# A change to a kernel

A Trainium2 kernel in raw Bass. Each change is traced through the code before it is run; then its result is given, and at the end why.

## The inputs

From the reference program:

~~~python
D_MODEL = 1024
BATCH = 1
SEQ = 2048
DEPTH = 1
MIX_WIDTH = D_MODEL
GLA_HEADS = 4
GLA_DV = (MIX_WIDTH // 2) // GLA_HEADS
GLA_DK = GLA_DV // 2
GLA_GATE_RANK = 16
GLA_GATE_NORM = 16.0
GLA_CHUNK = 16
RET_HEADS = 4
RET_DK = (MIX_WIDTH // 2) // RET_HEADS
RET_DV = RET_DK
RET_CHUNK = 128
ROPE_BASE = 10000.0
N_EXPERTS = 32
TOP_K = 4
D_EXPERT = D_MODEL
SWIGLU_LIMIT = 7.0
SWIGLU_ALPHA = 1.702
EPS = 1e-6
GLA_QK = GLA_HEADS * GLA_DK
GLA_VW = GLA_HEADS * GLA_DV
RET_QK = RET_HEADS * RET_DK
RET_VW = RET_HEADS * RET_DV
MIX_IN = 2 * GLA_QK + 2 * GLA_VW + GLA_GATE_RANK + 2 * RET_QK + 2 * RET_VW
kernel_name = 'hymba_gla_retnet_moe_adaln'
_drawn_inputs = setup_inputs
def setup_inputs(seed: int = 0) -> dict:
    key = jax.random.key(seed)
    ks = jax.random.split(key, 24)
    f32 = jnp.float32
    L, D, E, F = DEPTH, D_MODEL, N_EXPERTS, D_EXPERT
    nrm = lambda k, shape, fan: jax.random.normal(k, shape, f32) * (fan ** -0.5)
    x = jax.random.normal(ks[0], (BATCH, SEQ, D), f32)
    c = jax.random.normal(ks[1], (BATCH, D), f32)
    positions = (jnp.arange(SEQ, dtype=jnp.int32)[None, :]
                 + jax.random.randint(ks[2], (BATCH, 1), 0, 1024, dtype=jnp.int32))
    return {
        'x': x,
        'c': c,
        'positions': positions,
        'w_ada': nrm(ks[3], (L, D, 6 * D), D),
        'b_ada': 0.02 * jax.random.normal(ks[4], (L, 6 * D), f32),
        'norm1': 1.0 + 0.05 * jax.random.normal(ks[5], (L, D), f32),
        'w_in': nrm(ks[6], (L, D, MIX_IN), D),
        'w_gk2': nrm(ks[7], (L, GLA_GATE_RANK, GLA_QK), GLA_GATE_RANK),
        'b_gk': 0.1 * jax.random.normal(ks[8], (L, GLA_QK), f32),
        'gla_onorm': 1.0 + 0.05 * jax.random.normal(ks[9], (L, GLA_DV), f32),
        'ret_onorm': 1.0 + 0.05 * jax.random.normal(ks[10], (L, RET_DV), f32),
        'w_out': nrm(ks[11], (L, MIX_WIDTH, D), MIX_WIDTH),
        'norm2': 1.0 + 0.05 * jax.random.normal(ks[12], (L, D), f32),
        'w_router': nrm(ks[13], (L, D, E), D),
        'b_router': 0.01 * jax.random.normal(ks[14], (L, E), f32),
        'w_gu': nrm(ks[15], (L, E, D, 2 * F), D),
        'b_gu': 0.02 * jax.random.normal(ks[16], (L, E, 2 * F), f32),
        'w_down': nrm(ks[17], (L, E, F, D), F),
        'b_down': 0.02 * jax.random.normal(ks[18], (L, E, D), f32),
        'norm_f': 1.0 + 0.05 * jax.random.normal(ks[19], (D,), f32),
    }
def setup_inputs(seed=0):
    import zlib
    import numpy as np
    out = dict(_drawn_inputs(seed))
    spreads = {}
    factors = {'b_router': 2.673, 'b_gu': 6.905, 'b_down': 8.0}
    for name, (base, spread) in spreads.items():
        noise = np.random.default_rng([zlib.crc32(name.encode()), seed]).standard_normal(out[name].shape)
        drawn = base * np.exp(spread * noise) if base else spread * noise
        out[name] = __import__('jax').numpy.asarray(drawn.astype(out[name].dtype))
    for name, factor in factors.items():
        out[name] = (out[name] * factor).astype(out[name].dtype)
    return out
~~~

## The kernel

This version passes the check below. Parts that the changes do not touch are left out, as marked.

~~~python
from contextlib import ExitStack
import numpy as np
import concourse.bass as bass
from concourse import mybir
P = 128
F32 = mybir.dt.float32
F32R = mybir.dt.float32r
I32 = mybir.dt.int32
ALU = mybir.AluOpType
ACT = mybir.ActivationFunctionType
AX_X = mybir.AxisListType.X
D = 1024
S = 2048
NT = S // P
KD = D // P
N = 512
EPS = 1e-6
GH, GDK, GDV, RANK = 4, 64, 128, 16
RH, RDK = 4, 128
# ... lines 20 to 27 left out
E = 32
TOPK = 4
GT = 3
HALF, HR = GT, P // 2
# ... lines 32 to 36 left out
PIECES = 4
SK = KD // PIECES
RAW = 2 * PIECES
FIELDS = 7
LIMIT = 7.0
# ... lines 42 to 44 left out
class Kit:
    def __init__(self, nc, ctx, phase):
        self.nc, self.ctx, self.phase, self.signals = nc, ctx, phase, []
    def sb(self, name, shape, dt=F32):
        return self.ctx.enter_context(self.nc.sbuf_tensor(f"{self.phase}_{name}", shape, dt))
# ... lines 50 to 54 left out
    def sems(self, names):
        return [self.sem(n) for n in names.split()]
# ... lines 57 to 59 left out
class Steps:
    def __init__(self, eng, sem, per_turn=0):
        self.eng, self.sem, self.per_turn, self.base, self.n = eng, sem, per_turn, 0, 0
    def turn(self, i):
        self.base, self.n = i * self.per_turn, 0
    def __call__(self, ins, wait=True):
        ins.then_inc(self.sem, 1)
# ... lines 67 to 124 left out
    at, n = {}, 0
    for name, a in parts.items():
        at[name] = (n, a.shape[1])
# ... lines 128 to 131 left out
GAMMA_TILE = [float(np.exp(P * np.log(1.0 - 2.0 ** (-5.0 - h)))) for h in range(RH)]
def phase_modulation(nc, k, A, keep):
# ... lines 134 to 143 left out
    HALF = RDK // 2
# ... lines 145 to 147 left out
    acc = k.ps("acc", [P, 2, N])
    turned = k.ps("turned", [P, N])
    pos_in, pos_ready, pos_turned, angle_step, angle_ready, sin_done = k.sems(
# ... lines 151 to 156 left out
    c_in, b_in, const_in, exp_done, dve_step, row_ready, row_turned = k.sems(
        "c_in b_in const_in exp_done dve_step row_ready row_turned")
    silu_ready, acc_full, acc_read, scale_ready = k.sems("silu_ready acc_full acc_read scale_ready")
    zero_set, ssq_done, root_done = k.sems("zero_set ssq_done root_done")
# ... lines 161 to 165 left out
    with nc.Block() as block:
# ... lines 167 to 175 left out
        def _(act):
# ... lines 177 to 183 left out
            act.dma_start(b[:], row(A["b_ada"][:, 0:2 * D])).then_inc(b_in, 16)
# ... lines 185 to 189 left out
            nc.scalar.activation(rs[:], ssq[:], ACT.Sqrt, scale=1.0 / D, bias=keep["const"]("eps")).then_inc(root_done, 1)
# ... lines 191 to 196 left out
        def _(pool):
# ... lines 198 to 207 left out
            pool.dma_start(keep["h2"][S:ROWS, :].rearrange("r (a n) -> r a n", n=P),
                           zeros.to_broadcast([P, D // P, P])).then_inc(zero_out, 16)
# ... lines 210 to 213 left out
        def _(dve):
# ... lines 215 to 225 left out
            def evacuate(n):
# ... lines 227 to 231 left out
                nc.vector.tensor_tensor(out[:, cols], acc[:, n % 2], b[:, n * N:(n + 1) * N], ALU.add).then_inc(acc_read, 1)
# ... lines 233 to 274 left out
def phase_projection(nc, k, A, keep):
# ... lines 276 to 292 left out
    MODS, PIECES = 4, 2
# ... lines 294 to 297 left out
    piece_used, mod_full, mod_b_in, mod_ready, mod_out = k.sems("piece_used mod_full mod_b_in mod_ready mod_out")
    post_step, post_done = k.sems("post_step post_done")
# ... lines 300 to 302 left out
    acc = k.ps("acc", [P, 2, N])
    racc = k.ps("racc", [P, N])
    sq_done, dve_step, h_ready, t_done, hi_done, lo_done = k.sems(
        "sq_done dve_step h_ready t_done hi_done lo_done")
    whi_done, wlo_done, mm_done, acc_read, r_done, r_read, rank_in, rank_set, rhi_done, rlo_done = k.sems(
# ... lines 308 to 313 left out
    with nc.Block() as block:
# ... lines 315 to 362 left out
        def _(act):
# ... lines 364 to 373 left out
            def square(half, i):
# ... lines 375 to 379 left out
                nc.scalar.activation(rs[:, i % 2:i % 2 + 1], ssq[:, i % 2:i % 2 + 1], ACT.Sqrt, scale=1.0 / D,
                                     bias=keep["const"]("eps")).then_inc(sq_done, 1)
# ... lines 382 to 387 left out
            def evacuate(half, c, i):
                act.wait_ge(mm_done, (half * NC_IN + c) * HT + i + 2)
                act.wait_ge(out_done[i % 2], ((half * NC_IN + c) * (HT // 2) + i // 2 + 1) * 16)
                if c in (C_Q, C_K):
                    scale = keep["xi_zeta"][:, 0:RH] if c == C_Q else keep["xi_zeta"][:, RH:2 * RH]
                    for h in range(RH):
                        cols = slice(h * RDK, (h + 1) * RDK)
                        ins = nc.scalar.activation(stage[:, i % 2, cols], acc[:, i % 2, cols], ACT.Identity,
                                                   scale=scale[:, h:h + 1])
                    ins.then_inc(acc_read, 1)
# ... lines 398 to 429 left out
        def _(sp):
            with sp.Fori(0, 2) as half:
                for c in range(NC_IN):
# ... lines 433 to 439 left out
                    for b in range(2 if c == 0 else 0):
                        sp.wait_ge(r_read, half * 2 + b + 2)
                        sp.dma_start(keep["glr"][:, bass.ds((half * 2 + b) * N, N)], glr_stage[:]).then_inc(glr_out, 16)
# ... lines 443 to 446 left out
        def _(dve):
# ... lines 448 to 475 left out
            for half in range(2):
# ... lines 477 to 487 left out
                def mod_piece(m, s):
                    q = m * KD + s
                    dve.wait_ge(piece_in[s % PIECES], ((half * MODS + m) * (KD // PIECES) + s // PIECES + 1) * 16)
                    if s == 0:
                        ins = nc.vector.tensor_scalar(mod_sum[:], w_ada[:, 0], keep["silu"][:, 0:1], None, ALU.mult)
                    else:
                        dve.wait_ge(piece_used, half * MODS * KD + q)
                        ins = nc.vector.scalar_tensor_tensor(out=mod_sum[:], in0=w_ada[:, s % PIECES],
                                                             scalar=keep["silu"][:, s:s + 1], in1=mod_sum[:],
                                                             op0=ALU.mult, op1=ALU.add)
                    ins.then_inc(piece_used, 1)
# ... lines 499 to 589 left out
def phase_mixer(nc, k, A, keep):
# ... lines 591 to 604 left out
    w_out_in, g1_in, w_gated, w_hi_done, w_lo_done = k.sems("w_out_in g1_in w_gated w_hi_done w_lo_done")
# ... lines 606 to 617 left out
    R = k.sb("ret_state", [P, RH, RDK])
# ... lines 619 to 624 left out
    glr_in, glr_set, setup_dma, pool_set, wait_carrier = k.sems("glr_in glr_set setup_dma pool_set wait_carrier")
# ... lines 626 to 632 left out
        at, width = CONST_AT[name]
# ... lines 634 to 638 left out
    with nc.Block() as block:
        @block.sync
        def _(sp):
# ... lines 642 to 649 left out
            def load_early(t, u):
# ... lines 651 to 653 left out
                sp.dma_start(early[:, u, 0:N], proj_t[:, bass.ds(t, 1), 0:N]).then_inc(early_in[u], 16)
                sp.dma_start(early[:, u, N:3 * N], proj_t[:, bass.ds(t, 1), C_RQ:C_RQ + 2 * N]).then_inc(early_in[u], 16)
            def load_values(t, u):
# ... lines 657 to 659 left out
                sp.dma_start(late[:, u, GV:GV + N], proj_t[:, bass.ds(t, 1), C_GV:C_GV + N]).then_inc(values_in[u], 16)
                sp.dma_start(late[:, u, RK:RK + 2 * N], proj_t[:, bass.ds(t, 1), C_RK:C_RK + 2 * N]).then_inc(values_in[u], 16)
            def load_gates(t, u):
                sp.wait_ge(ev["out"], t + 1)
                sp.sem_inc(wait_carrier, 1)
                sp.dma_start(late[:, u, GG:GG + N], proj_t[:, bass.ds(t, 1), C_GG:C_GG + N]).then_inc(gates_in[u], 16)
                sp.dma_start(late[:, u, RG:RG + N], proj_t[:, bass.ds(t, 1), C_RG:C_RG + N]).then_inc(gates_in[u], 16)
            def store(t, u):
                sp.wait_ge(ev["out"], t + 3)
                sp.sem_inc(wait_carrier, 1)
                sp.dma_start(o_t[:, bass.ds(t + 1, 1)], o_out[:, u]).then_inc(o_done[u], 16)
# ... lines 671 to 696 left out
        def _(pool):
# ... lines 698 to 703 left out
            def low_rank(t):
                pool.wait_ge(ev["z"], t + 2)
                nc.gpsimd.tensor_copy(glr[:], glr_t[:, bass.ds(t * P, P)]).then_inc(ev["glr"], 1)
            def k_up(t, u, j):
                pool.wait_ge(early_in[u], (j + 1) * 32)
                pool.wait_ge(ev["exps"], t + 3)
                pool.wait_ge(ev["gu"], t + 1)
                nc.gpsimd.tensor_tensor(kup[:, u], early[:, u, C_GK:C_GK + GH * GDK], eb[:, u, 2 * P:4 * P],
                                        ALU.mult).then_inc(ev["kup"], 1)
            def gate_weights(u, j):
# ... lines 714 to 717 left out
                nc.gpsimd.tensor_tensor(at, at, g1[:, bass.ds(c, 1)], ALU.mult).then_inc(w_gated, 1)
# ... lines 719 to 732 left out
        def _(act):
            load_ln_exp(nc)
            def logs(t):
# ... lines 736 to 741 left out
                nc.scalar.activation(az_l[:], az_e[:], ACT.Ln, bias=const("ones")[:, 0:1]).then_inc(ev["ln"], 1)
# ... lines 743 to 762 left out
            def roots(t):
                act.wait_ge(ev["red"], t + 3)
                act.wait_ge(ev["sqg"], t + 3)
                nc.scalar.activation(lnv[:], var[:], ACT.Ln, scale=1.0 / GDV, bias=const("eps")).then_inc(ev["lnv"], 1)
# ... lines 767 to 769 left out
            def gla_out(t, u):
# ... lines 771 to 775 left out
                for h in range(GH):
                    ins = nc.scalar.activation(sq[:, h], oc[:, u, h], ACT.Square, accum_out=var[:, h:h + 1])
                ins.then_inc(ev["sqg"], 1)
# ... lines 779 to 810 left out
        def _(dve):
# ... lines 812 to 820 left out
            def differences(t):
# ... lines 822 to 828 left out
                for c in range(NSUB):
                    ref = c * SUB + SUB // 2 - 1
                    ins = nc.vector.tensor_tensor(dk[:, :, kfrom[c]:kfrom[c] + kcols[c]], bp[:, :, 0:kcols[c]],
                                                  bp[:, :, ref:ref + 1].to_broadcast([P, PAIR, kcols[c]]), ALU.subtract)
                ins.then_inc(ev["d"], 1)
# ... lines 834 to 853 left out
            def output(t, u, j):
# ... lines 855 to 857 left out
                for h in range(2 * GH):
                    gate = (GG if h < GH else RG - GH * GDV) + h * GDV
                    ins = nc.vector.scalar_tensor_tensor(out=o_out[:, u, h * GDV:(h + 1) * GDV], in0=oc[:, u, h],
                                                         scalar=r8[:, h:h + 1], in1=late[:, u, gate:gate + GDV],
                                                         op0=ALU.mult, op1=ALU.mult)
                ins.then_inc(ev["out"], 1)
            def step(i, u, j):
# ... lines 865 to 867 left out
                for c in range(NSUB):
                    cols = slice(c * SUB, (c + 1) * SUB)
                    ins = nc.vector.tensor_tensor(
                        sg[0:kcols[c], :, cols], heads(b_gs[:], GH)[0:kcols[c], :, cols],
                        const("causal_scaled")[0:kcols[c], cols].unsqueeze(1).to_broadcast([kcols[c], GH, SUB]), ALU.mult)
                ins.then_inc(ev["sg"], 1)
# ... lines 874 to 882 left out
                dve.wait_ge(ev["gu"], now)
                dve.wait_ge(ev["go"], now)
                for h in range(GH):
                    pr, rows = h // 2, slice((h % 2) * GDK, (h % 2 + 1) * GDK)
                    cols = slice((h % 2) * GDV, (h % 2 + 1) * GDV)
                    ins = nc.vector.scalar_tensor_tensor(
                        out=St[rows, pr, cols], in0=St[rows, pr, cols], scalar=eb[rows, u, (pr + 1) * P - 1:(pr + 1) * P],
                        in1=b_gu[rows, pr * 2 * GDV + cols.start:pr * 2 * GDV + cols.stop], op0=ALU.mult, op1=ALU.add)
                ins.then_inc(ev["gS"], 1)
                dve.wait_ge(ev["ru"], now)
                dve.wait_ge(ev["ro"], now)
                for h in range(RH):
                    ins = nc.vector.scalar_tensor_tensor(out=R[:, h], in0=R[:, h], scalar=GAMMA_TILE[h],
                                                         in1=b_ru[:, h * RDK:(h + 1) * RDK], op0=ALU.mult, op1=ALU.add)
                ins.then_inc(ev["rR"], 1)
# ... lines 898 to 918 left out
        def _(pe):
# ... lines 920 to 946 left out
            def step(i, u, j):
# ... lines 948 to 989 left out
                mm.then_inc(ev["gu"], 1)
# ... lines 991 to 1003 left out
def routing_programs(nc, k, A, keep):
# ... lines 1005 to 1036 left out
    acc, tp, tq = k.ps("acc", [P, 2, N]), k.ps("tp", [P, KD, P]), k.ps("tq", [P, KD, P])
    names = ("x2a rkr t1 ohi olo mma mm x2 sq lnv rs h2 t2 h2t lg lgs ex W mask rk wt wtc bd yi rec stored").split()
    ev = {n: k.sem("ev_" + n) for n in names}
    setup_dma, pool_set, dve_step, h2_out, place_out, empty_set, empty_out = k.sems(
# ... lines 1041 to 1043 left out
    first_in, first_hi, first_lo, bd_gated, bd_hi, bd_lo = k.sems("first_in first_hi first_lo bd_gated bd_hi bd_lo")
    wait_carrier, table_ready, table_t = k.sems("wait_carrier table_ready table_t")
# ... lines 1046 to 1053 left out
    def sync(sp):
        def load_o(i, u):
            sp.wait_ge(ev["t1"], i + 1)
            sp.dma_start(o[:, u], o_t[:, bass.ds(i + 1, 1)]).then_inc(o_in[u], 16)
        def load_x(i, u):
            sp.wait_ge(ev["x2"], i + 1)
            sp.dma_start(x[:, u], x_t[:, bass.ds(i, 1)]).then_inc(x_in[u], 16)
# ... lines 1061 to 1071 left out
        def store_y(t, u):
            sp.wait_ge(ev["yi"], t + 3)
            sp.sem_inc(wait_carrier, 1)
            for half in range(2):
                sp.dma_start(y_t[half][:, bass.ds(t, 1)], yi[:, u, half * N:(half + 1) * N]).then_inc(y_out[u], 16)
# ... lines 1077 to 1112 left out
    def scalar(act):
# ... lines 1114 to 1127 left out
        def step(i, u, j):
# ... lines 1129 to 1132 left out
            nc.scalar.activation(lnv[:], ssq[:], ACT.Ln, scale=1.0 / D, bias=const("eps")).then_inc(ev["lnv"], 1)
# ... lines 1134 to 1142 left out
            act.dma_start(h2_t[:, bass.ds(i, 1)], h2[:]).then_inc(h2_out, 16)
            act.wait_ge(ev["t2"], now)
            act.wait_ge(ev["lg"], last)
            for b in range(2):
                ins = nc.scalar.copy(h2T[:, 4 * b:4 * b + 4], tq[:, 4 * b:4 * b + 4])
            ins.then_inc(ev["h2t"], 1)
# ... lines 1149 to 1153 left out
            nc.scalar.activation(ex[:], lg[:], ACT.Exp, bias=neg[:]).then_inc(ev["ex"], 1)
# ... lines 1155 to 1162 left out
    def vector(dve):
# ... lines 1164 to 1167 left out
        SETUP, BEFORE, PER = own.n + 1, 15, 25
        def setup():
# ... lines 1170 to 1174 left out
            lo = slice(E, 2 * E)
            nc.vector.tensor_tensor(bd3[lo], bd[lo], bd3[lo], ALU.subtract).then_inc(bd_lo, 1)
# ... lines 1177 to 1185 left out
        def residual(t, u, j, c):
# ... lines 1187 to 1189 left out
            nc.vector.tensor_tensor(x2[:, u, cols], acc[:, c], x[:, u, cols], ALU.add).then_inc(ev["x2" if c else "x2a"], 1)
# ... lines 1191 to 1289 left out
        number, expert = const("number"), col[:, 1:2]
# ... lines 1291 to 1302 left out
        one = sel[:, 0:1]
# ... lines 1304 to 1324 left out
    def tensor(pe):
# ... lines 1326 to 1332 left out
        def product(t, u, c, s0=0, s1=KD):
# ... lines 1334 to 1336 left out
            for s in range(s0, s1):
                at = c * GH + s % GH
                mm = split_product(nc, acc[:, c], ohi[:, u, s], olo[:, u, s], w_hi[:, s // GH, at], w_lo[:, s // GH, at],
# ... lines 1340 to 1342 left out
        def step(i, u, j):
# ... lines 1344 to 1368 left out
            nc.tensor.matmul(sm[:, E:2 * E], const("before"), mask[:], start=True, stop=True)
# ... lines 1370 to 1397 left out
        nc.tensor.matmul(sm[:, E:2 * E], tT[:], const("before")[0:E, 0:E], start=True, stop=True)
        nc.tensor.matmul(sm[:, 2 * E:3 * E], hT[:], const("before")[0:E, 0:E], start=True, stop=True).then_inc(table_t, 1)
# ... lines 1400 to 1405 left out
def expert_programs(nc, k, A, keep):
    const = keep["const"]
    NCH, NGU = 6, 4
    raw = pieces_of(keep["raw"])
    whi, wlo = ([keep["first"][:, part], keep["split"][:, part]] for part in range(2))
    ahi, alo = k.sb("a_hi", [P, SLOTS, KD, P], F32R), k.sb("a_lo", [P, GT, KD, P], F32R)
    bias = k.sb("bias", [P, 2 * D])
    g2 = k.sb("g2", [P, D])
    xs = k.sb("rows", [P, SLOTS, D])
    xhi, xlo = (keep["split"][:, part].rearrange("p s n -> p (s n)").rearrange("p (t s n) -> p t s n", t=SLOTS, s=KD)
# ... lines 1416 to 1422 stand in the diff
    word = k.sb("word", [1, NG + 1], I32)
    acc = k.ps("acc", [P, 5, N])
    tx = k.ps("tx", [P, 2, 4, P])
# ... lines 1426 to 1435 stand in the diff
    raw_in = [k.sem(f"raw_in{s}") for s in range(RAW)]
    gu_b = A["b_gu"].rearrange("o e n -> (o e) n")
# ... lines 1438 to 1444 stand in the diff
    def column(c):
        return (c % 2) * D + (c // 2) * N
    EXPERT, TILES, BEFORE, PLACE, COUNT, TOTAL, HALVES = range(FIELDS)
    WORD = 1 << 23
    def field(eng, g, f, most):
        return eng.value_load(table[0:1, bass.ds(g * FIELDS + f, 1)], min_val=0, max_val=most)
    def load_word(eng, g):
        return eng.value_load(word[0:1, bass.ds(g, 1)], min_val=0, max_val=WORD - 1)
    def full_tiles(w, shift=0):
        return (w >> shift) & (HALF_BIT - 1)
    def half_tiles(w, shift=0):
        return (w >> (shift + 2)) & 1
    def place_in(w, after=0):
        return ((w >> 14) + after).with_bounds(min_val=0, max_val=PLACES - 1)
    class Group:
        def __init__(self, eng, g):
            self.word = load_word(eng, g)
            self.T, self.H = full_tiles(self.word), half_tiles(self.word)
            self.nT, self.nH = full_tiles(self.word, 3), half_tiles(self.word, 3)
            self.U, self.nU = self.T + self.H, self.nT + self.nH
            self.before = (self.word >> 6) & 255
            self.g = g
        def has(self, t):
            return self.H > 0 if t == HALF else self.T > t
        def chunk_tile(self, c, t):
            if t == HALF:
                return self.before * NCH + self.U * (c + 1) + 1
            return self.before * NCH + self.U * c + (t + 2)
        def chunks_before(self, c):
            return self.before * NCH + self.U * c + 1
        def pair_tile(self, q, t):
            if t == HALF:
                return self.before * 2 + self.U * (q + 1) + 1
            return self.before * 2 + self.U * q + (t + 2)
        def turn(self, t):
            return self.before + self.H + t if t else self.before
        def landed(self, tiles):
            return (self.before + tiles) * 16 + 16
        def pieces(self, n):
            return self.g * (PIECES * NCH) + (n + RAW)
    def sync(sp):
        sp.wait_ge(rows_left, LEFT)
        sp.sem_inc(hi_done, PIECES)
        sp.sem_inc(lo_done, RAW + PIECES)
        sp.sem_inc(read_done, 1)
        sp.wait_ge(rows_in, 16)
        sp.dma_start(g2[:], keep["mods"][:, 3]).then_inc(g2_in, 16)
        sp.wait_ge(word_set, 1)
# ... lines 1493 to 1498 stand in the diff
                expert = field(sp, g, EXPERT, E - 1)
# ... lines 1500 to 1512 stand in the diff
    def gpsimd(pool):
        for s in (ta_done, alo_done, act_done):
            pool.sem_inc(s, 1)
        pool.sem_inc(tx_done, 1)
        def fetch_tile(t, rows=P):
            pool.indirect_dma_start(out=xs[0:rows, t], out_offset=None, in_=keep["h2"],
                                    in_offset=bass.IndirectOffsetOnAxis(ap=next_token[0:rows, t:t + 1], axis=0)
                                    ).then_inc(rows_in, 16)
        pool.wait_ge(rec_in, 16)
        nc.gpsimd.tensor_copy(next_token[:, 0:GT], rec[:, 0:GT, 0]).then_inc(next_set, 1)
        pool.wait_ge(next_set, 1)
        pool.sem_inc(wait_carrier, 1)
        fetch_tile(0)
        nc.gpsimd.memset(rec[:, PLACES:], S).then_inc(pad_set, 1)
        pool.wait_ge(pad_set, 1)
        nc.gpsimd.memset(xs[HR:P, HALF], 0.0).then_inc(pad_set, 1)
        nc.gpsimd.memset(act_row[HR:P, HALF], 0.0).then_inc(pad_set, 1)
        pool.wait_ge(rows_in, 16)
        pool.wait_ge(word_set, 1)
        first = full_tiles(load_word(pool, 0))
        for t in range(1, GT):
            with pool.If(first > t):
                fetch_tile(t)
        for half in range(2):
            pool.dma_start(keep["y"][half][S:S + 1, 0:NG + 1].bitcast(I32), word[:]).then_inc(y_out[half], 16)
# ... lines 1538 to 1543 stand in the diff
                next_word = load_word(pool, g + 1)
                with pool.If(G.nT > 0):
                    pool.wait_ge(tx_done, G.before + G.U + 1)
                    pool.sem_inc(wait_carrier, 1)
                    place = place_in(next_word)
                    nc.gpsimd.tensor_copy(next_token[:, 0:GT], rec[:, bass.ds(place, GT), 0]).then_inc(next_set, 1)
                    place = place_in(next_word, G.nT)
                    nc.gpsimd.tensor_copy(next_token[:, HALF:SLOTS], rec[:, bass.ds(place, 1), 0]).then_inc(next_set, 1)
                    pool.wait_ge(next_set, g * 2 + 3)
                    pool.sem_inc(wait_carrier, 1)
                    for t in range(GT):
                        with pool.If(G.nT > t):
                            fetch_tile(t)
                    with pool.If(G.nH > 0):
                        fetch_tile(HALF, HR)
                for half in range(2):
                    pool.wait_ge(y_out[half], G.landed(0))
                    pool.sem_inc(wait_carrier, 1)
                place = place_in(G.word)
                nc.gpsimd.tensor_copy(token[:, 0:GT], rec[:, bass.ds(place, GT), 0]).then_inc(token_set, 1)
                nc.gpsimd.tensor_copy(share[:, 0:GT], rec[:].bitcast(F32)[:, bass.ds(place, GT), 1]).then_inc(share_set, 1)
                place = place_in(G.word, G.T)
                nc.gpsimd.tensor_copy(token[:, HALF:SLOTS], rec[:, bass.ds(place, 1), 0]).then_inc(token_set, 1)
# ... lines 1567 to 1572 stand in the diff
                            rows = HR if t == HALF else P
                            pool.wait_ge(read_done, G.chunk_tile(c, t))
                            pool.sem_inc(wait_carrier, 1)
                            pool.indirect_dma_start(
                                out=keep["y"][c - NGU],
                                out_offset=bass.IndirectOffsetOnAxis(ap=token[0:rows, t:t + 1], axis=0),
                                in_=weighted_at(c, t), in_offset=None, compute_op=ALU.add).then_inc(y_out[c - NGU], 16)
        for half in range(2):
            pool.wait_ge(y_out[half], total * 16 + 16)
    def scalar(act):
# ... lines 1583 to 1594 left out
        def rows_hi(turn, t):
            act.wait_ge(tx_done, turn + 2)
            n = HR if t == HALF else P
            for b in range(2):
                nc.scalar.copy(xhi[:, t, 4 * b:4 * b + 4, 0:n], tx[:, b, :, 0:n]).then_inc(xhi_done, 1)
        nc.scalar.activation(act_row[:, 0, 0:1], const("eps"), ACT.Silu).then_inc(sg_set, 1)
        act.wait_ge(sg_set, 1)
        act.wait_ge(rows_in, 16)
        act.dma_start(rec[:, GT:PLACES], listed[:, GT:PLACES]).then_inc(rest_in, 16)
        rows_hi(0, 0)
        act.wait_ge(word_set, 1)
        count = field(act, 0, COUNT, NG)
        with act.Fori(0, NG) as g:
            with act.If(count > g):
                G = Group(act, g)
                nT = G.nT
                def activations_hi(q, t):
                    act.wait_ge(ta_done, G.pair_tile(q, t))
                    n = HR if t == HALF else P
# ... lines 1614 to 1620 stand in the diff
                        rows_hi(G.turn(t), t)
                for n in range(PIECES, 2 * PIECES + PIECES // 2):
                    if n % 2 == 0 and n // 2 - 1 < GT:
                        own_rows_hi(n // 2 - 1)
                    weights_hi(g, n, G.chunks_before(n // PIECES - 1))
                for t in range(SLOTS):
                    with act.If(G.has(t)):
                        if t < 2:
                            act.wait_ge(y_out[t], G.landed(0))
# ... lines 1630 to 1632 left out
                for t in range(SLOTS):
                    with act.If(G.has(t)):
# ... lines 1635 to 1637 left out
                for t in range(SLOTS):
                    with act.If(G.has(t)):
# ... lines 1640 to 1643 left out
                with act.If(nT > 0):
                    rows_hi(G.before + G.U, 0)
                for n in range(5 * PIECES + PIECES // 2, 6 * PIECES):
                    weights_hi(g, n, G.chunks_before(NGU))
                for t in range(1, SLOTS):
                    with act.If(G.has(t)):
                        activations_hi(1, t)
                with act.If(G.nH > 0):
                    rows_hi(G.before + G.U + 1, HALF)
                for half in range(2):
                    with act.If(nT > 0):
                        for n in range(half * PIECES // 2, (half + 1) * PIECES // 2):
                            weights_hi(g + 1, n, G.chunks_before(NGU + 1))
                act.nop()
    def vector(dve):
        dve.wait_ge(rows_left, LEFT)
        dve.wait_ge(keep["table_t"], 3)
        own = Steps(dve, word_step)
# ... lines 1662 to 1664 left out
        one, made = fields[:, 0:NG + 1], word[:].unsqueeze(2)
# ... lines 1666 to 1677 left out
                                    ALU.subtract).then_inc(lo_done, 1)
        def rows_lo(turn, t):
            n = HR if t == HALF else P
            for b in range(2):
                dve.wait_ge(xhi_done, turn * 2 + (b + 1))
                at = slice(4 * b, 4 * b + 4)
                out = xhi[:, t, at, HR:P] if t == HALF else xlo[:, t, at]
                nc.vector.tensor_tensor(out, tx[:, b, :, 0:n], xhi[:, t, at, 0:n], ALU.subtract).then_inc(xlo_done, 1)
        def join(G, c):
# ... lines 1687 to 1695 stand in the diff
            c = 2 * q
            if t == HALF:
                if q == 0:
                    dve.wait_ge(y_out[1], G.landed(0))
                    dve.wait_ge(act_done, G.before * 2 + 1)
# ... lines 1701 to 1710 stand in the diff
                dve.wait_ge(act_done, G.before * 2 + 1)
            elif t < 2:
                dve.wait_ge(act_done, G.before * 2 + G.U + 1)
            else:
                dve.wait_ge(sg_done, G.pair_tile(q, t - 2) - 1)
            dve.wait_ge(mm_done, G.chunk_tile(c, t))
            nc.vector.tensor_tensor(gu[:, t % 2], acc[:, bank(c, t)], bias[:, column(c):column(c) + N],
                                    ALU.add).then_inc(read_done, 1)
        def up_times_gate(G, q, t):
            c, u = 2 * q + 1, t % 2
# ... lines 1721 to 1734 stand in the diff
                dve.wait_ge(sg_done, G.before * 2 + G.U * (q + 1))
            else:
                dve.wait_ge(act_done, G.pair_tile(q, t - 2))
            nc.vector.scalar_tensor_tensor(out=gu[:, u], in0=acc[:, bank(c, t)], scalar=1.0,
                                           in1=bias[:, column(c):column(c) + N], op0=ALU.add,
                                           op1=ALU.add).then_inc(read_done, 1)
            dve.wait_ge(read_done, G.chunk_tile(c, t))
            nc.vector.tensor_scalar(gu[:, u], gu[:, u], LIMIT + 1.0, 1.0 - LIMIT, ALU.min, ALU.max).then_inc(clip_step, 1)
            dve.wait_ge(clip_step, G.pair_tile(q, t) - 1)
            nc.vector.scalar_tensor_tensor(out=act_row[:, t], in0=act_row[:, t], scalar=float(MOST_GATE),
                                           in1=gu[:, u], op0=ALU.min, op1=ALU.mult).then_inc(act_done, 1)
# ... lines 1746 to 1752 left out
        count = field(dve, 0, COUNT, NG)
        with dve.Fori(0, NG) as g:
            with dve.If(count > g):
                G = Group(dve, g)
                G.halves = field(dve, g, HALVES, E)
                nT = G.nT
                def activations_lo(q, t):
                    s = slice(4 * q, 4 * q + 4)
                    dve.wait_ge(ahi_done, G.pair_tile(q, t) - 1)
                    out, n = (ahi[:, t, s, HR:P], HR) if t == HALF else (alo[:, t, s], P)
                    nc.vector.tensor_tensor(out, ta[:, :, 0:n], ahi[:, t, s, 0:n], ALU.subtract).then_inc(alo_done, 1)
                def weigh(c, t):
# ... lines 1765 to 1773 stand in the diff
                    if c == NGU and t == 0:
                        dve.wait_ge(share_set, G.g * 2 + 2)
                    if c == NGU + 1 and t == 0:
                        dve.wait_ge(y_out[1], G.landed(0))
                    if c == NGU + 1 and t == 1:
                        dve.wait_ge(y_out[0], G.landed(G.U))
                    nc.vector.scalar_tensor_tensor(
                        out=weighted_at(c, t), in0=acc[:, bank(c, t)],
                        scalar=share[:, t:t + 1],
                        in1=g2[:, cols], op0=ALU.mult, op1=ALU.mult).then_inc(read_done, 1)
                def own_rows_lo(t):
                    with dve.If(G.T > t):
                        rows_lo(G.turn(t), t)
                for c in range(NGU):
# ... lines 1788 to 1791 left out
                    for t in range(SLOTS):
                        with dve.If(G.has(t)):
# ... lines 1794 to 1802 left out
                with dve.If(nT > 0):
                    rows_lo(G.before + G.U, 0)
                for n in range(5 * PIECES + PIECES // 2, 6 * PIECES):
                    weights_lo(g, n)
                weigh(NGU, 0)
                for t in range(1, SLOTS):
                    with dve.If(G.has(t)):
                        activations_lo(1, t)
                        weigh(NGU, t)
                with dve.If(G.nH > 0):
                    rows_lo(G.before + G.U + 1, HALF)
                with dve.If(nT > 0):
                    for n in range(PIECES):
                        weights_lo(g + 1, n)
                for t in range(SLOTS):
                    with dve.If(G.has(t)):
                        weigh(NGU + 1, t)
                dve.nop()
    def tensor(pe):
# ... lines 1822 to 1826 left out
        def activations(G, q, t):
            pe.wait_ge(act_done, G.pair_tile(q, t))
            pe.wait_ge(alo_done, G.pair_tile(q, t) - 1)
            for s in range(4):
                mm = nc.tensor.transpose(ta[:, s], act_row[:, t, s * P:(s + 1) * P], ident)
# ... lines 1832 to 1834 left out
        pe.wait_ge(rows_in, 16)
# ... lines 1836 to 1838 left out
        pe.wait_ge(pad_set, 3)
        count = field(pe, 0, COUNT, NG)
        with pe.Fori(0, NG) as g:
            with pe.If(count > g):
                G = Group(pe, g)
                nT = G.nT
                def next_row():
                    with pe.If(nT > 0):
                        pe.wait_ge(rows_in, (G.before + G.U + G.nU) * 16)
                        pe.wait_ge(xlo_done, (G.before + G.U) * 2 + 2)
                        rows(0)
                def next_half():
                    with pe.If(G.nH > 0):
                        pe.wait_ge(xlo_done, (G.before + G.U) * 2 + 4)
                        rows(HALF)
                def own_rows(t):
                    with pe.If(G.T > t):
                        pe.wait_ge(rows_in, (G.before + G.U) * 16)
                        pe.wait_ge(xlo_done, G.turn(t) * 2 + 2)
                        rows(t)
                for c in range(NCH):
                    pe.wait_ge(lo_done, G.pieces(PIECES * c + 1))
                    for t in range(SLOTS):
                        with pe.If(G.has(t)):
                            if c == 0:
                                pe.wait_ge(xlo_done, G.before * 2 + 6 if t == HALF else G.turn(t) * 2 + 4)
                            if t > 0:
                                pe.wait_ge(read_done, G.chunk_tile(c - 1, t) if c else G.chunks_before(0))
                            elif c >= 2:
                                pe.wait_ge(read_done, G.chunk_tile(c - 2, 0))
                            a_hi, a_lo = (xhi, xlo) if c < NGU else (ahi, alo)
                            for s in range(KD):
# ... lines 1871 to 1880 left out
                                if c == NGU and t == 0:
                                    if s == 0:
                                        pe.wait_ge(alo_done, G.before * 2 + G.U + 1)
# ... lines 1884 to 1901 left out
                pe.wait_ge(read_done, G.chunk_tile(NGU, 0))
                pe.nop()
    return sync, gpsimd, scalar, vector, tensor
def phase_tokens(nc, k, A, keep):
    keep["rows_left"], keep["table_step"] = k.sems("rows_left table_step")
# ... lines 1907 to 1910 left out
    expert = expert_programs(nc, k, A, keep)
# ... lines 1912 to 1932 left out
def phase_finish(nc, k, A, keep):
# ... lines 1934 to 1939 left out
    nf_in, sq_done, rms_done, inv_done, done = k.sems("nf_in sq_done rms_done inv_done done")
# ... lines 1941 to 1944 left out
    with nc.Block() as block:
        @block.sync
        def _(sp):
            sp.dma_start(nf[:], A["norm_f"].partition_broadcast(P)).then_inc(nf_in, 16)
# ... lines 1949 to 1954 left out
        def _(act):
            for i in range(NT):
# ... lines 1957 to 1959 left out
                nc.scalar.activation(rms[:, i:i + 1], ssq[:, i:i + 1], ACT.Sqrt, scale=1.0 / D,
                                     bias=const("eps")).then_inc(rms_done, 1)
# ... lines 1962 to 2024 left out
def kernel(**inputs):
# ... lines 2026 to 2030 left out
    A = {n: nc.dram_tensor("in_" + n, a.shape, mybir.dt.from_np(a.dtype), kind="ExternalInput").ap()
# ... lines 2032 to 2036 left out
~~~

## The check

Each version is built for the chip and then run in the instruction-level simulator with its race detector on. The run must end, and the outputs must be finite and agree with the reference within bounds. A version can fail by a data race, a semaphore race, a deadlock, NaN or inf, wrong values, a read of memory that it has not written, or a refusal by the build. The simulator fills memory that was never written with NaN and refuses most reads of bytes that still belong to an earlier tile.

## Change 1, to the kernel above

~~~diff
--- before.py
+++ after.py
@@ -1416,7 +1416,9 @@
                 for part in (2, 3))
     gu = k.sb("gate_up", [P, 2, N])
     act_row = k.sb("act_row", [P, SLOTS, N])
-    half_lo, half_gu = k.sb("half_lo", [HR, N]), k.sb("half_gate_up", [HR, N])
+    half_tiles_own = k.sb("half_lo_gate_up", [P, 2, N])
+    half_lo, half_gu = half_tiles_own[0:HR, 0], half_tiles_own[0:HR, 1]
+    bias_rows = [half_tiles_own[p:p + 1].rearrange("p a n -> p (a n)") for p in (HR, HR + 32)]
     rec = k.sb("rec", [P, PLACES + GT, 2], I32)
     next_token, token, share = k.sb("next_token", [P, SLOTS], I32), k.sb("token", [P, SLOTS], I32), k.sb("share", [P, SLOTS])
     table = k.sb("table", [1, FIELDS * (NG + 2)], I32)
@@ -1426,10 +1428,10 @@
     ta = k.ps("ta", [P, 4, P])
     (word_set, rec_in, g2_in, g2_set, bias_in, hi_done, lo_done, mm_done, read_done, sg_done, act_done,
      ta_done, ahi_done, alo_done, tx_done, xhi_done, xlo_done, rows_in, y_out0, y_out1, clip_step, wait_carrier,
-     sg_set, word_step, next_set, token_set, share_set, rest_in, pad_set, half_step) = k.sems(
+     sg_set, word_step, next_set, token_set, share_set, rest_in, pad_set, half_step, bias_set) = k.sems(
          "word_set rec_in g2_in g2_set bias_in hi_done lo_done mm_done read_done sg_done act_done "
          "ta_done ahi_done alo_done tx_done xhi_done xlo_done rows_in y_out0 y_out1 clip_step wait_carrier "
-         "sg_set word_step next_set token_set share_set rest_in pad_set half_step")
+         "sg_set word_step next_set token_set share_set rest_in pad_set half_step bias_set")
     rows_left, LEFT = keep["rows_left"], 5
     y_out = [y_out0, y_out1]
     mm_piece = [k.sem(f"mm_piece{j}") for j in range(PIECES - 1)] + [mm_done]
@@ -1438,7 +1440,7 @@
     MOST_GATE = SIG * LIMIT / (1.0 + np.exp(-SIG * LIMIT))
     def weighted_at(c, t):
         if t == HALF:
-            return half_gu[:] if c == NGU + 1 else act_row[0:HR, HALF]
+            return half_gu if c == NGU + 1 else act_row[0:HR, HALF]
         return gu[:, 1] if c == NGU + 1 and t == 0 else act_row[:, t]
     def bank(c, t):
         return c % 2 if t == 0 else t + 1
@@ -1493,6 +1495,10 @@
         sp.wait_ge(rows_in, full_tiles(load_word(sp, 0)) * 16)
         sp.sem_inc(wait_carrier, 1)
         count = field(sp, 0, COUNT, NG)
+        def load_bias_rows(of):
+            for j in range(2):
+                sp.dma_start(bias_rows[j], gu_b[bass.ds(of, 1), j * D:(j + 1) * D]).then_inc(bias_in, 16)
+        load_bias_rows(field(sp, 0, EXPERT, E - 1))
         with sp.Fori(0, NG) as g:
             with sp.If(count > g):
                 G = Group(sp, g)
@@ -1500,13 +1506,13 @@
                 def load(n, of):
                     sp.wait_ge(lo_done, G.pieces(n - RAW + 1))
                     sp.dma_start(raw[:, n % RAW], expert_piece(A, of, n % (PIECES * NCH))).then_inc(raw_in[n % RAW], 16)
-                sp.wait_ge(act_done, G.before * 2 + 1)
-                sp.dma_start(bias[:], gu_b[bass.ds(expert, 1), :].rearrange("o n -> (o n)").partition_broadcast(P)
-                             ).then_inc(bias_in, 16)
                 for n in range(RAW, PIECES * NCH):
                     load(n, expert)
                 next_expert = field(sp, g + 1, EXPERT, E - 1)
                 with sp.If(G.nT > 0):
+                    sp.wait_ge(bias_set, g * 2 + 2)
+                    sp.sem_inc(wait_carrier, 1)
+                    load_bias_rows(next_expert)
                     for n in range(PIECES * NCH, PIECES * NCH + RAW):
                         load(n, next_expert)
                 sp.nop()
@@ -1538,6 +1544,14 @@
         pool.wait_ge(rest_in, 16)
         pool.wait_ge(pad_set, 3)
         count, total = field(pool, 0, COUNT, NG), field(pool, 0, TOTAL, NG * SLOTS)
+        def spread_bias(turn):
+            pool.wait_ge(bias_in, turn * 32 + 32)
+            pool.sem_inc(wait_carrier, 1)
+            for j in range(2):
+                nc.gpsimd.partition_broadcast(bias[:, j * D:(j + 1) * D], bias_rows[j], P).then_inc(bias_set, 1)
+                pool.wait_ge(bias_set, turn * 2 + j + 1)
+                pool.sem_inc(wait_carrier, 1)
+        spread_bias(0)
         with pool.Fori(0, NG) as g:
             with pool.If(count > g):
                 G = Group(pool, g)
@@ -1567,6 +1581,12 @@
                 nc.gpsimd.tensor_copy(share[:, HALF:SLOTS], rec[:].bitcast(F32)[:, bass.ds(place, 1), 1]).then_inc(share_set, 1)
                 pool.wait_ge(token_set, g * 2 + 2)
                 pool.sem_inc(wait_carrier, 1)
+                with pool.If(G.nT > 0):
+                    pool.wait_ge(act_done, (G.before + G.U) * 2 + 1)
+                    pool.sem_inc(wait_carrier, 1)
+                    pool.wait_ge(share_set, g * 2 + 2)
+                    pool.sem_inc(wait_carrier, 1)
+                    spread_bias(g + 1)
                 for c in (NGU, NGU + 1):
                     for t in range(SLOTS):
                         with pool.If(G.has(t)):
@@ -1614,7 +1634,7 @@
                     nc.scalar.copy(ahi[:, t, 4 * q:4 * q + 4, 0:n], ta[:, :, 0:n]).then_inc(ahi_done, 1)
                 def gate(q, t):
                     act.wait_ge(read_done, G.chunk_tile(2 * q, t))
-                    out, gate_in = (act_row[0:HR, t], half_gu[:]) if t == HALF else (act_row[:, t], gu[:, t % 2])
+                    out, gate_in = (act_row[0:HR, t], half_gu) if t == HALF else (act_row[:, t], gu[:, t % 2])
                     nc.scalar.activation(out, gate_in, ACT.Silu, scale=SIG).then_inc(sg_done, 1)
                 def own_rows_hi(t):
                     with act.If(G.T > t):
@@ -1687,9 +1707,9 @@
             dve.wait_ge(mm_done, G.chunk_tile(c, HALF))
             lo = acc[HR:P, bank(c, HALF)]
             if c < NGU:
-                ins = nc.vector.tensor_tensor(half_lo[:], lo, bias[HR:P, column(c):column(c) + N], ALU.add)
+                ins = nc.vector.tensor_tensor(half_lo, lo, bias[HR:P, column(c):column(c) + N], ALU.add)
             else:
-                ins = nc.vector.tensor_copy(half_lo[:], lo)
+                ins = nc.vector.tensor_copy(half_lo, lo)
             ins.then_inc(half_step, 1)
             dve.wait_ge(half_step, G.halves * 8 + (c + 1 if c < NGU else 2 * c - 3))
         def gate_bias(G, g, q, t):
@@ -1701,10 +1721,10 @@
                 else:
                     dve.wait_ge(act_done, G.pair_tile(0, HALF))
                 join(G, c)
-                nc.vector.tensor_tensor(half_gu[:], acc[0:HR, bank(c, t)], half_lo[:], ALU.add).then_inc(read_done, 1)
+                nc.vector.tensor_tensor(half_gu, acc[0:HR, bank(c, t)], half_lo, ALU.add).then_inc(read_done, 1)
                 return
             if q == 0 and t == 0:
-                dve.wait_ge(bias_in, (g + 1) * 16)
+                dve.wait_ge(bias_set, g * 2 + 2)
             if q == 0 and t == 1:
                 dve.wait_ge(y_out[1], G.landed(0))
             if q == 0 and t < 2:
@@ -1721,14 +1741,14 @@
             if t == HALF:
                 dve.wait_ge(sg_done, G.pair_tile(q, t) - 1)
                 join(G, c)
-                nc.vector.scalar_tensor_tensor(out=half_gu[:], in0=acc[0:HR, bank(c, t)], scalar=1.0, in1=half_lo[:],
+                nc.vector.scalar_tensor_tensor(out=half_gu, in0=acc[0:HR, bank(c, t)], scalar=1.0, in1=half_lo,
                                                op0=ALU.add, op1=ALU.add).then_inc(read_done, 1)
                 dve.wait_ge(read_done, G.chunk_tile(c, t))
-                nc.vector.tensor_scalar(half_gu[:], half_gu[:], LIMIT + 1.0, 1.0 - LIMIT, ALU.min, ALU.max
+                nc.vector.tensor_scalar(half_gu, half_gu, LIMIT + 1.0, 1.0 - LIMIT, ALU.min, ALU.max
                                         ).then_inc(clip_step, 1)
                 dve.wait_ge(clip_step, G.pair_tile(q, t) - 1)
                 nc.vector.scalar_tensor_tensor(out=act_row[0:HR, t], in0=act_row[0:HR, t], scalar=float(MOST_GATE),
-                                               in1=half_gu[:], op0=ALU.min, op1=ALU.mult).then_inc(act_done, 1)
+                                               in1=half_gu, op0=ALU.min, op1=ALU.mult).then_inc(act_done, 1)
                 return
             dve.wait_ge(mm_done, G.chunk_tile(c, t))
             if t < 2:
@@ -1765,9 +1785,9 @@
                     cols = slice((c - NGU) * N, (c - NGU + 1) * N)
                     if t == HALF:
                         join(G, c)
-                        nc.vector.tensor_tensor(half_lo[:], acc[0:HR, bank(c, t)], half_lo[:], ALU.add).then_inc(half_step, 1)
+                        nc.vector.tensor_tensor(half_lo, acc[0:HR, bank(c, t)], half_lo, ALU.add).then_inc(half_step, 1)
                         dve.wait_ge(half_step, G.halves * 8 + 2 * (c - 1))
-                        nc.vector.scalar_tensor_tensor(out=weighted_at(c, t), in0=half_lo[:], scalar=share[0:HR, t:t + 1],
+                        nc.vector.scalar_tensor_tensor(out=weighted_at(c, t), in0=half_lo, scalar=share[0:HR, t:t + 1],
                                                        in1=g2[0:HR, cols], op0=ALU.mult, op1=ALU.mult).then_inc(read_done, 1)
                         return
                     dve.wait_ge(mm_done, G.chunk_tile(c, t))
~~~

### Trace

1. Hunks in order.
   - `half_lo`, `half_gu` ([64,512] each) become partitions 0 to 63 of `half_tiles_own` [128,2,512]. Partitions 64 and 96 hold two `bias_rows`, each [1,1024].
   - Semaphore `bias_set` is added.
   - `weighted_at` drops `[:]`.
   - SP: the replicated load of `bias` and its `act_done` wait go. `load_bias_rows` runs before the loop and again under `G.nT > 0`, behind a `bias_set` wait.
   - Pool: `spread_bias` broadcasts the rows into `bias`, before the loop and late in each group.
   - ACT and DVE: views lose `[:]`; the DVE waits on `bias_set` instead of `bias_in`.

2. Space and views. Two [64,512] fp32 tensors reserved 2048 + 2048 = 4096 bytes on every partition; one [128,2,512] tensor takes 4096 bytes. There is no growth. `half_tiles_own[0:HR, 0]` is [64,512], the shape of the former `half_lo[:]`; index 1 gives `half_gu`. A row `half_tiles_own[64:65]` rearranged gives [1,1024], and D = 1024. Row j covers DRAM columns j*D to (j+1)*D of a 2*D row. The DVE's `half_lo` and `half_gu` operands still start at partition 0, so quadrants are as before.

3. Do row DMAs overwrite half-tile scratch? The DMAs write partitions 64 and 96 only. Writers of `half_lo` and `half_gu` touch partitions 0 to 63. The bytes are disjoint by partition, so nothing needs ordering.

4. First-trip counts. `load_bias_rows(field(sp, 0, EXPERT, E - 1))` follows the `word_set` wait and the neighbouring COUNT read of the same table. Its two DMAs add 32 to `bias_in`. Pool `spread_bias(0)` waits for 0*32+32 = 32. The two DMAs share a semaphore. The Trainium skill's DMA page warns that a partial count can be met by mixed increments, but here the wait asks for the full total of both, and no third DMA is in flight. Both rows have landed. The broadcasts bring `bias_set` to 1, then 2. The DVE at q=0, t=0 of group 0 waits for 2.

5. Middle trip g=1 and overlap of row loads. In group 0, SP waits for `bias_set` >= 2 before `load_bias_rows(next_expert)`. Both broadcasts of turn 0 have then finished reading, and their Pool wait already observed `bias_in` = 32. The next DMAs raise it to 64, and `spread_bias(1)` waits for 64, reaching `bias_set` 3 and 4. The DVE in group 1 waits for 4. In group 1 SP waits for 4 before the next load. No increment can satisfy another turn's wait.

6. Is `bias` overwritten while the DVE still reads it? `spread_bias(g + 1)` sits behind `pool.wait_ge(act_done, (G.before + G.U) * 2 + 1)`. Pool seeds `act_done` with 1, and every tile adds one for each q. With before=0 and U=3, the wait is 7 = 1+6, every activation of the group. The bias readers are `gate_bias`, `up_times_gate` and `join` for c < NGU, each ahead of that tile's `act_done`. After c = 3 no chunk reads bias: `join` with c >= NGU takes the `tensor_copy` branch. The removed SP wait was the same total seen from the next group, `G.before * 2 + 1`. The write is ordered behind the reads.

7. Does every tile of the new group read behind the new wait? Only q=0, t=0 waits on `bias_set`; later tiles follow it on the DVE. HALF runs last in the SLOTS loop, and slot 0 must exist. The next row and weight fetches for a half tile are themselves under `nT > 0`, so the code takes a live group to have T >= 1. The wait always runs first.

8. Could Pool's new wait deadlock the group? Pool is before the c = NGU scatters. Reaching the full `act_done` needs DVE, ACT and PE work of chunks 0 to 3. Printed waits in that part include `y_out[...] >= landed(0)`, which concerns previous groups' scatters, and Pool already waited for them. The waits `y_out[0] >= landed(G.U)` and `share_set` belong to `weigh`, after chunk 3, and `share_set` has been raised by then. The added Pool wait on `share_set` asks for g*2+2: at g=0, two copies give 2.

9. Could `bias_in` fail to arrive? SP loads pieces 8 to 23 first; piece 23 waits for `lo_done` >= g*24 + 16 + 8 = 24, piece 15 split given the initial 8+4. Piece 15 belongs to chunk 3, needed by PE before the `act_done` that Pool already awaits. Its split does not need this group's scatters in any printed line. SP's `bias_set >= g*2+2` was met by the preceding spread. Rows arrive, Pool goes on, scatters follow. The exact placement of `weights_lo` for those pieces is in lines left out; chunk 3 requires them through `pe.wait_ge(lo_done, G.pieces(PIECES * c + 1))` in any case.

10. Last trip. With nT = 0, SP loads no row and Pool spreads none, under the same condition on the same word. With count = C, totals are 32*C and 2*C; nobody waits for more. A count of NG is covered by `word` having NG+1 entries and `table` NG+2.

11. Pool ordering. The Trainium skill's GPSIMD page says consecutive Pool instructions are no barrier between Q7 cores. The broadcast reads rows written by DMA, behind `bias_in`, and writes `bias`, which the DVE reads behind `bias_set`. The second broadcast waits for the first and touches other columns. The token and share copies are fenced by their waits. Nothing relies on Pool queue order.

12. Legality of `nc.gpsimd.partition_broadcast(bias[:, ...], bias_rows[j], P)`. Both operands are SBUF fp32, [1,1024] to [128,1024], starting at partition 64 or 96 and at 0. GPSIMD may cross partitions and needs no PSUM here. Whether this instruction takes its source from any start partition, or needs a loaded library, the Trainium skill does not say. This remains the open risk. The start partitions are quadrant-aligned.

13. Values. `column(c)` spans 0 to 2047 of `bias`: both halves written, on all 128 partitions, including 64 to 127 used by `join`. Expert numbers match: row 0 uses field 0, later rows field g+1.

14. Weighing: no fault appears in counts, lifetimes or progress. The riskiest access is Pool's overwrite of `bias` for the next expert, closed by `pool.wait_ge(act_done, (G.before + G.U) * 2 + 1)`. The residual doubt is the broadcast instruction's source rule. The forecast is a pass.

Verdict before the run: it passes the check (chance of passing: 76 in 100).

### Result

The version failed with a data race.

~~~text
RaceCondition: Serialization hazard (Pool instruction with Q7 core 4 reading SBUF partitions 64-79 then Pool instruction with Q7 core 0 reading SBUF partitions 64-79): the earlier instruction completes at semaphore $167 >= 80 and engine Pool has only waited for $167 >= 48 when the current instruction issues; two Q7 cores both reading, or both writing, the same 16 SBUF partitions at the same time can corrupt data and hang the Pool engine (seen on trn2 hardware). Make the Pool engine wait for the earlier instruction's completion before it issues the current one.
Earlier instruction:
I-7959 :  PL DMACopy out=[dt.float32@tok_rows_set+3072:[[4096, 64], [1, 1024]]] in=[dt.float32@h2_rows_set:[[1024, 2176], [1, 1024]], dt.int32@tok_next_token_set+3:[[4, 64], [1, 1]], R[Pool_last_index_7957]] queue=qPoolDynamic mode=Copy oob_is_err=True cce_op=AluOpType.bypass single_packet=False ant_dge_precooked=False  update:S[tok_rows_in]+=16
Current instruction:
I-8040 :  PL PartitionBroadcast out=[dt.float32@tok_bias_set:[[2048, 128], [1, 1024]]] in=[dt.float32@tok_half_lo_gate_up_set+65536:[[1024, 1], [1, 1024]]] isa_opcode=240 verify=True op_name=PartitionBroadcast _channels=128  update:S[tok_bias_set]++1
~~~

## Trying a fix

The message sets `fetch_tile(HALF, HR)`, whose DMACopy reads `next_token`, against a broadcast from row 64. The fetch's read on core 4 and the broadcast's on core 0 are both counted on partitions 64-79: Pool compute counts cores from the operand's start partition, so `bias_rows[0]` at `HR` belongs to core 0. The fetch ends at `rows_in` 80; Pool is known to be past 48 only. That fits before = 0, U = 3 and nU = 2: (0 + 3 + 2) * 16 = 80. `spread_bias(g + 1)` set it off, behind waits on `act_done`, `share_set` and `bias_in`, none covering the next group's fetches. A repair can supply that wait before both broadcasts; row 96 needs it too. `spread_bias(0)` is covered through SP's `rows_in` wait ahead of the row loads. Waiting here leaves the storage layout alone.

~~~diff
--- before.py
+++ after.py
@@ -1587,4 +1587,6 @@
                     pool.wait_ge(share_set, g * 2 + 2)
                     pool.sem_inc(wait_carrier, 1)
+                    pool.wait_ge(rows_in, (G.before + G.U + G.nU) * 16)
+                    pool.sem_inc(wait_carrier, 1)
                     spread_bias(g + 1)
                 for c in (NGU, NGU + 1):
~~~

The wait counts every row fetch issued up to this point, the same total as in `next_row`, so both broadcasts follow the reads of the tile indices. All those fetches are already issued by Pool and depend on no later scatter, so no cycle appears; the next `rows_in` increments follow this wait on Pool. Earlier scatters are covered by the `y_out` waits. What remains is a fault in later groups or in the broadcast that this stop hid. Chance of passing: 82 in 100.

The patched version passed the check.

The pass confirms that one wait for `(G.before + G.U + G.nU) * 16` before `spread_bias(g + 1)` is enough for the check; the patched version was not run on a chip. It cures the fault by real completion and keeps the whole change. It gives up the overlap of the next group's fetches with the broadcasts, and this group's scatters queue behind that wait. The run did not test row 96 alone.

## Why change 1 failed

The message gives the deciding rule: two Q7 cores must not both read, or both write, the same 16 partitions at the same time. Before the change an SP load filled `bias`, and the Pool reads printed after the fetches start at partition 0. Why a fetch with 64 index rows counts on core 4 is not printed.

A chip is at risk too: the message says that the overlap can corrupt data and hang the Pool engine, as seen on trn2.

The trace in hindsight. Step 11 went wrong. It examined the data dependences of Pool instructions and closed with "Nothing relies on Pool queue order". It listed the token and share copies and the two broadcasts, but not the fetches that `fetch_tile(t)` and `fetch_tile(HALF, HR)` issue earlier in the same turn. Step 12 called the start partitions 64 and 96 quadrant-aligned, without asking which core would read them.

The printed code showed both halves: `for p in (HR, HR + 32)` sets the unusual starts, and the Pool waits that the change added name `act_done`, `share_set`, `bias_in` and `bias_set`, but not `rows_in`.

Step 9 also overreached. `G.pieces(PIECES * c + 1)` at c=3, g=0 is 21, which by that step's own count shows piece 12 split, not piece 15. Step 14 then called the overwrite of `bias` the riskiest access and found no fault, while the unfenced pair was the broadcast's read and the earlier fetch.

To carry over. When a GpSimd instruction gains an operand that starts above partition 0, count its Q7 cores from that start. Then look at every other Pool instruction, earlier or later and indirect DMAs included, that may read the partitions that it reads, or write those that it writes, from another core, and check that Pool waits for the first of the two to complete before it issues the second.
